# A change to a kernel

A Trainium2 kernel in raw Bass. Each change is traced through the code before it is run; then its result is given, and at the end why.

## The inputs

From the reference program:

~~~python
D_MODEL = 1024
BATCH = 1
SEQ = 256
DEPTH = 2
HEAD_DIM = 64
N_Q_HEADS = 8
N_KV_HEADS = 2
GQA_GROUP = N_Q_HEADS // N_KV_HEADS
WINDOW = 128
ROPE_THETA = 10000.0
RET_HEADS = 4
RET_QK_DIM = 128
RET_V_DIM = 2 * RET_QK_DIM
RET_CHUNK = 128
RET_THETA = 10000.0
D_FF = 4 * D_MODEL
EPS = 1e-6
ATT_Q = N_Q_HEADS * HEAD_DIM
ATT_KV = N_KV_HEADS * HEAD_DIM
RET_QK = RET_HEADS * RET_QK_DIM
RET_V = RET_HEADS * RET_V_DIM
SPLIT_SIZES = (ATT_Q, ATT_KV, ATT_KV, RET_QK, RET_QK, RET_V, RET_V, D_MODEL, D_MODEL)
W_IN = sum(SPLIT_SIZES)
SPLIT_POINTS = tuple(int(v) for v in np.cumsum(SPLIT_SIZES)[:-1])
ATT_WIDTH = D_MODEL // 2
HEAD_DIM_2 = 128
ATT_HEADS = ATT_WIDTH // HEAD_DIM_2
ROT_DIM = HEAD_DIM_2 // 4
ROPE_THETA_2 = 500000.0
MOBA_BLOCK = 256
MOBA_TOPK = 3
Q_CHUNK = 128
POOL_WIDTH = D_MODEL // 2
POOL_WINDOWS = (2, 4, 8, 16)
POOL_GROUPS = len(POOL_WINDOWS)
POOL_GROUP_W = POOL_WIDTH // POOL_GROUPS
EVEN_IN = 4 * ATT_WIDTH + 2 * POOL_WIDTH
S5_STATE = 64
def setup_inputs(seed=0):
    out = dict(first_inputs(seed))
    for name, value in second_inputs(seed + 1).items():
        if name != "x":
            out[name + "_2"] = value
    return out
def setup_inputs(seed=0):
    import zlib
    import numpy as np
    out = dict(_drawn_inputs(seed))
    spreads = {}
    factors = {'o_lam_re_2': 8.0,
     'o_b_re_2': 2.979,
     'o_b_im_2': 3.315,
     'o_c_re_2': 2.919,
     'o_c_im_2': 3.127,
     'o_glu_b_2': 8.0,
     'o_ln_b_2': 8.0}
    for name, (base, spread) in spreads.items():
        noise = np.random.default_rng([zlib.crc32(name.encode()), seed]).standard_normal(out[name].shape)
        drawn = base * np.exp(spread * noise) if base else spread * noise
        out[name] = jnp.asarray(drawn.astype(out[name].dtype))
    for name, factor in factors.items():
        out[name] = (out[name] * factor).astype(out[name].dtype)
    return out
~~~

## The kernel

This version passes the check below. Parts that the changes do not touch are left out, as marked.

~~~python
from contextlib import ExitStack
import concourse.bass as bass
import numpy as np
from concourse import mybir
F32 = mybir.dt.float32
F32R = mybir.dt.float32r
ALU = mybir.AluOpType
ACT = mybir.ActivationFunctionType
AX_X = mybir.AxisListType.X
P = 128
D = 1024
SEQ = 256
DEPTH = 2
T = SEQ // P
KD = D // P
COLS = 512
KP = 4
# ... lines 18 to 21 left out
Q_HEADS = 8
KV_HEADS = 2
PAIRS = Q_HEADS // 2
RET_HEADS = 4
RET_QK = 128
RET_V = 256
BLOCK = 32
BLOCKS = P // BLOCK
# ... lines 30 to 44 left out
TWO_PI = 6.2831850
# ... lines 46 to 58 stand in the diff
ARENA = 19968
# ... lines 60 to 68 stand in the diff
E_OUT_PIECE = E_PIECE + 12
# ... lines 70 to 91 left out
SPLIT_RING = 3
# ... lines 93 to 98 stand in the diff
    f = np.float32
# ... lines 100 to 104 left out
    half = HEAD // 2
# ... lines 106 to 117 left out
    before = np.where(part[None, :] > part[:, None], 0.0, NEG)
# ... lines 119 to 130 left out
    at, where = 0, {}
# ... lines 132 to 136 left out
def build_program(nc, ins, consts, where, out):
    ctx = ExitStack()
    with ctx:
        def sb(name, shape, dt=F32):
            return ctx.enter_context(nc.sbuf_tensor(name, shape, dt))
        def sem(name):
            return ctx.enter_context(nc.semaphore(name))
# ... lines 144 to 155 left out
        hT_hi, hT_lo = hT[:, :, 0, :], hT[:, :, 1, :]
        uT_at = nc.sbuf_base
        uT_hi = sb("uT_hi", [P, KD, SEQ], F32R)
        uT_lo = sb("uT_lo", [P, KD, SEQ], F32R)
# ... lines 160 to 174 left out
        arena_at = nc.sbuf_base
        arena = sb("arena", [P, STACK_AT + 4 * HALF * CONV_SPAN])
# ... lines 177 to 188 left out
        ret_ss = sb("ret_ss", [P, T, RET_HEADS])
        ret_ms = sb("ret_ms", [P, T, RET_HEADS])
        ret_rstd = sb("ret_rstd", [P, T, RET_HEADS])
# ... lines 192 to 218 left out
        def area(start, *shape):
            n = int(np.prod(shape))
            assert start + n <= ARENA, (start, shape)
            v = arena[:, start:start + n]
            if len(shape) == 2:
                return v.rearrange("p (a b) -> p a b", a=shape[0])
            if len(shape) == 3:
                return v.rearrange("p (a b c) -> p a b c", a=shape[0], b=shape[1])
            return v
        z_ret = area(0, T, 2 * RET_HEADS * RET_QK)
        z_att = area(2048, T, 768)
        z_rv = area(3584, T, D)
        z_rg = area(5632, T, D)
        z_ga = area(7680, T, D)
        z_gb = area(9728, T, D)
        aqT = area(11776, PAIRS, SEQ)
# ... lines 235 to 242 stand in the diff
        a_moved = area(15360, T * BLOCKS, A_SLOTS * BLOCK)
# ... lines 244 to 249 stand in the diff
        relu_buf = area(16384, 2, 512)
# ... lines 251 to 296 left out
        bank = ctx.enter_context(nc.psum_tensor("bank", [P, 8, 512], F32))
        OUT = [bank[:, 0, :], bank[:, 1, :]]
        YA_BANKS = [bank[:, i, :] for i in (2, 5)]
# ... lines 300 to 306 left out
        UP = [bank[:, i, :] for i in (0, 1, 6, 7)]
        UP_PAIR = [bank[:, 2 * i:2 * i + 2, :] for i in (0, 3)]
        ROWS_T = [bank[:, i, :] for i in (6, 7, 3, 4)]
        ACC = [[bank[:, 2, :], bank[:, 3, :]], [bank[:, 4, :], bank[:, 5, :]]]
# ... lines 311 to 332 left out
        out_free = [sem(f"out_free{i}") for i in range(2)]
# ... lines 334 to 348 left out
        turned_lo = sem("turned_lo")
# ... lines 350 to 356 left out
        aT_ready = sem("aT_ready")
        tanh_ready = sem("tanh_ready")
# ... lines 359 to 361 left out
        scores_read = sem("scores_read")
# ... lines 363 to 369 left out
        oT_hi = sem("oT_hi")
        oT_lo = sem("oT_lo")
        s_far_done = sem("s_far_done")
        s_far_ready = sem("s_far_ready")
        ret_done = sem("ret_done")
        ret_sq = sem("ret_sq")
# ... lines 376 to 381 stand in the diff
        up_hi = sem("up_hi")
# ... lines 383 to 460 left out
        def square_piece(w, c, half):
            return w.rearrange("(k p) n -> p k n", p=P)[:, half * KP:half * KP + KP, c * COLS:(c + 1) * COLS]
# ... lines 463 to 474 stand in the diff
            if n < O_OUT_USE:
                return GLU_PIECE + n - GLU_USE
            return O_OUT_PIECE + 2 * (n - O_OUT_USE) + 1
        def stat_count(n, t):
            if n in (2 * DEPTH + 2, 2 * DEPTH + 3):
# ... lines 480 to 486 stand in the diff
            else:
# ... lines 488 to 493 left out
        def rotate_pairs(eng, o, l, t, tmp, between=lambda part: None):
            for g in (RQ, RK):
                eng.wait_ge(out_free[t], l * USES + g + 1)
# ... lines 497 to 544 left out
        def _(sp):
# ... lines 546 to 567 left out
            def load(piece):
                if n[0] == 4:
                    small_inputs()
                    sp.dma_start(const[:, FIRST_TABLES:], consts[:, FIRST_TABLES:]).then_inc(const_landed, 16)
                p = n[0]
                if p == O_PIECE + 6:
                    sp.wait_ge(s5_turned, 4)
                elif RAW_SLOTS[p] in RAW_SLOTS[:p]:
                    piece_split(sp, raw_before(p))
                if p == 0:
                    for k in range(2):
                        sp.dma_start(raw[:, 0, k:k + 1, :], piece[:, k:k + 1, :]).then_inc(first_landed[k], 16)
                    sp.dma_start(raw[:, 0, KP // 2:KP, :], piece[:, KP // 2:KP, :]).then_inc(raw_landed[0], 16)
                    rows_of_x(1, x_landed)
                elif p == 1:
                    sp.dma_start(raw[:, 1, 0:KP // 2, :], piece[:, 0:KP // 2, :]).then_inc(second_landed, 16)
                    sp.dma_start(raw[:, 1, KP // 2:KP, :], piece[:, KP // 2:KP, :]).then_inc(raw_landed[1], 16)
                else:
                    sp.dma_start(raw_at(p)[:, :, 0:piece.shape[2]], piece).then_inc(raw_landed[RAW_SLOTS[p]], 16)
                n[0] += 1
            def store_rows(dst, src, done):
                sp.dma_start(dst, src).then_inc(done, 16)
            def fetch_blocks(dst, src, done):
                for b in range(BLOCKS):
                    at = slice(b * BLOCK, (b + 1) * BLOCK)
                    sp.dma_start(dst[at, :, :], src.rearrange("(u q) (b x) -> b q u x", q=BLOCK, b=BLOCKS)[b]).then_inc(done, 16)
            def blocks_moved(l, piece):
# ... lines 595 to 601 left out
                if piece == 14:
                    sp.wait_ge(rope_done[0], l + 1)
                    store_rows(a_bounce[0:P, :], a_rows[:, 0, :], a_stored[0])
                if piece == 15:
                    sp.wait_ge(rope_done[1], l + 1)
                    store_rows(a_bounce[P:2 * P, :], a_rows[:, 1, :], a_stored[1])
# ... lines 608 to 624 stand in the diff
                            sp.wait_ge(out_free[t], l * USES + USE_UP)
# ... lines 626 to 680 left out
        def _(pe):
# ... lines 682 to 686 left out
            def products(parts, start, stop, shared=False, rows_hi=None, rows_lo=None, amid=None):
                for i, (dst, a_hi, a_lo, b_hi, b_lo, rows_moving) in enumerate(parts):
                    first, last_one = start and i == 0, stop and i == len(parts) - 1
                    if rows_hi is not None:
                        rows_hi(i)
                    pe.matmul(dst, a_hi, b_hi, start=first, stop=False, skip_group_check=shared)
                    if rows_lo is None:
                        pe.matmul(dst, a_hi, b_lo, start=False, stop=False, skip_group_check=shared)
                        mm = pe.matmul(dst, a_lo, b_hi, start=False, stop=last_one, skip_group_check=shared)
                    elif rows_moving:
                        pe.matmul(dst, a_lo, b_hi, start=False, stop=False, skip_group_check=shared)
                    else:
                        pe.matmul(dst, a_hi, b_lo, start=False, stop=False, skip_group_check=shared)
                    if i == 1 and amid is not None:
                        amid()
                if rows_lo is not None:
                    for i, (dst, a_hi, a_lo, b_hi, b_lo, rows_moving) in enumerate(parts):
                        rows_lo(i)
                        last_one = stop and i == len(parts) - 1
                        if rows_moving:
                            mm = pe.matmul(dst, a_hi, b_lo, start=False, stop=last_one, skip_group_check=shared)
                        else:
                            mm = pe.matmul(dst, a_lo, b_hi, start=False, stop=last_one, skip_group_check=shared)
                return mm
# ... lines 711 to 725 left out
            def rows_turned(turn, k0):
                def wait(ready):
                    return lambda i: pe.wait_ge(ready, 4 * turn + (k0 + i) // 2 + 1) if i % 2 == 0 else None
                return {"rows_hi": wait(turned_hi), "rows_lo": wait(turned_lo)}
# ... lines 730 to 856 left out
            def turn_rows(src, ready, need, groups=((0,), (1,), (2, 3)), tiles=range(T)):
                for banks in groups:
                    for t in tiles:
                        for i in banks:
                            pe.wait_ge(ready(t), need(t, i))
                            for k in (2 * i, 2 * i + 1):
                                c = (k % 2) * SEQ + t * P
                                last = pe.transpose(ROWS_T[i][:, c:c + P], src[:, t, k * P:(k + 1) * P], ident)
                            if t == T - 1:
                                last.then_inc(turned, 1)
# ... lines 867 to 878 left out
            def window(l, g):
# ... lines 880 to 891 left out
                if g == 6:
                    pe.wait_ge(s_ret_ready, 2 * l + 1)
# ... lines 894 to 903 stand in the diff
                    for e, rows_e, kv in heads:
                        pe.matmul(bank[:, 6 + e, 0:P], aqT[rows_e, i, 0:P], akT[rows_e, kv, 0:P], start=True, stop=True)
                    for e, rows_e, kv in heads:
# ... lines 907 to 936 stand in the diff
                        for e in range(2):
                            kv = (2 * i + e) // (Q_HEADS // KV_HEADS)
                            v_at = slice(640 + kv * HEAD, 640 + (kv + 1) * HEAD)
# ... lines 940 to 955 stand in the diff
                s = [(p0 + i) % SPLIT_RING for i in range(2)]
# ... lines 957 to 963 stand in the diff
                    return pe.matmul(UP[j][:, 0:SEQ], w_lo[:, s[i], kk, at[j]], hT_hi[:, i * KP + kk, :], start=False,
                                     stop=(i == 1 and kk == KP - 1), skip_group_check=True)
                def upper_first():
                    parts = [(UP[0][:, 0:SEQ], w_hi[:, s[0], kk, at[0]], w_lo[:, s[0], kk, at[0]], hT_hi[:, kk, :], hT_lo[:, kk, :], True)
# ... lines 968 to 974 stand in the diff
# ... lines 975 to 1057 left out
            def mlp_down(l, f):
                pe.wait_ge(up_lo, 2 * (l * F_GROUPS + f + 1))
                for c in range(2):
# ... lines 1061 to 1063 left out
                    for t in range(T):
                        at = slice(t * P, (t + 1) * P)
                        k0 = (f % 2) * HALF
                        parts = [(ACC[t][c], uT_hi[:, k0 + j, at], uT_lo[:, k0 + j, at], w_hi[:, s, j, :], w_lo[:, s, j, :], False)
# ... lines 1068 to 1075 left out
            for l in range(DEPTH):
# ... lines 1077 to 1080 left out
                else:
                    turn_rows(x, lambda t: x_mlp, lambda t, i: 4 * (l - 1) + 2 * (i // 2) + t + 1)
                for g in range(W_IN_GROUPS):
                    if l == 0 and g == 1:
# ... lines 1085 to 1107 stand in the diff
                mlp_up(l, 1)
# ... lines 1109 to 1119 left out
            for i in range(4):
                for j in (2 * i, 2 * i + 1):
                    for t in range(T):
                        c = (j % 2) * SEQ + t * P
                        src = (zq, zk)[j // ATT2_HEADS][:, t, (j % ATT2_HEADS) * P:(j % ATT2_HEADS + 1) * P]
# ... lines 1125 to 1295 left out
        def _(act):
# ... lines 1297 to 1306 left out
            def step(p):
                split(p + AHEAD)
# ... lines 1309 to 1320 left out
            def turn_hi(ph, gain=None, scale=1.0, banks=range(4)):
                for i in banks:
                    act.wait_ge(turned, 4 * ph + i + 1)
                    if gain is None:
                        last = act.activation(hT_hi[:, 2 * i:2 * i + 2, :], ROWS_T[i].rearrange("p (k t) -> p k t", k=2), copy, scale=scale)
                    else:
                        for k in (2 * i, 2 * i + 1):
                            last = act.activation(hT_hi[:, k, :], ROWS_T[i][:, (k % 2) * SEQ:(k % 2 + 1) * SEQ], copy,
                                                  scale=vec[:, gain + k:gain + k + 1])
                    last.then_inc(turned_hi, 1)
# ... lines 1331 to 1344 left out
            for k in range(2, 4):
                last = act.activation(hT_hi[:, k, :], ROWS_T[1][:, (k % 2) * SEQ:(k % 2 + 1) * SEQ], copy,
                                      scale=vec[:, V_MIX + k:V_MIX + k + 1])
# ... lines 1348 to 1358 left out
            act.activation(w_hi[:, 1, KP // 2:KP, :], raw[:, 1, KP // 2:KP, :], copy).then_inc(hi_ready, 1)
# ... lines 1360 to 1364 left out
            def vectors_turned():
                act.wait_ge(vec_turned, 3)
                act.activation(vec[:, V_MLP:], bank[:, 5, V_MLP:V_ROWS], copy).then_inc(vec_ready, 1)
                act.activation(s5_dt[:, :], bank[:, 4, 0:S5_TILES], ACT.Exp).then_inc(vec_ready, 1)
                act.wait_ge(vec_ready, 3)
# ... lines 1370 to 1401 stand in the diff
                    return rstd[:, 2 * l, t:t + 1]
                def half(t):
                    return half_rstd[:, l, t:t + 1]
                if g == RQ:
                    for t in range(T):
# ... lines 1407 to 1410 left out
                        act.activation(z_ret[:, t, 0:512], OUT[t], copy, scale=full(t)).then_inc(out_free[t], 1)
# ... lines 1412 to 1428 left out
            def mlp_upper(l, f):
                for b in range(2):
# ... lines 1431 to 1434 left out
                    if f >= 2:
                        act.wait_ge(piece_used, l * PIECES + DOWN_PIECE[f - 2] + 2)
                    k = (f % 2) * HALF + 2 * b
                    act.activation(uT_hi[:, k:k + 2, :].rearrange("p k t -> p (k t)"), sq_buf[:, b, :], copy).then_inc(up_hi, 1)
# ... lines 1439 to 1466 stand in the diff
                for f in range(2):
# ... lines 1468 to 1470 left out
                for f in range(F_GROUPS):
# ... lines 1472 to 1474 left out
                    if l == DEPTH - 1 and f in (F_GROUPS - 3, F_GROUPS - 2):
                        act.wait_ge(s5_angles, 2)
                        table = (s5_sin, s5_cos)[f - (F_GROUPS - 3)][:, :, :].rearrange("p s t -> p (s t)")
                        act.activation(table, table, ACT.Sin, scale=TWO_PI).then_inc(s5_tables, 1)
# ... lines 1479 to 1490 left out
            def gained_squares(t, c):
                act.wait_ge(xg_ready, 2 * t + c + 1)
                act.activation(final_junk[:, 2 * t + c, :], xg[:, t, c * COLS:(c + 1) * COLS], ACT.Square, scale=D ** -0.5,
                               accum_out=ssq[:, fin + 1, t, c:c + 1]).then_inc(sq_done[t], 1)
# ... lines 1495 to 1642 left out
        def _(dve):
# ... lines 1644 to 1652 left out
            def step(p):
                split(p + AHEAD)
# ... lines 1655 to 1658 left out
            def turn_lo(ph, gain=None, scale=1.0, banks=range(4)):
                for i in banks:
                    dve.wait_ge(turned_hi, 4 * ph + i + 1)
                    for k in (2 * i, 2 * i + 1):
                        last = dve.scalar_tensor_tensor(
                            out=hT_lo[:, k, :], in0=ROWS_T[i][:, (k % 2) * SEQ:(k % 2 + 1) * SEQ],
                            scalar=scale if gain is None else vec[:, gain + k:gain + k + 1],
                            in1=hT_hi[:, k, :].bitcast(F32), op0=ALU.mult, op1=ALU.subtract)
                    last.then_inc(turned_lo, 1)
# ... lines 1668 to 1690 left out
            def half_lower(p, half, upper, count, done):
                k = slice(half * KP // 2, (half + 1) * KP // 2)
                dve.wait_ge(upper, count)
                dve.tensor_tensor(w_lo[:, p, k, :], raw[:, p, k, :], w_hi[:, p, k, :].bitcast(F32), ALU.subtract).then_inc(done, 1)
# ... lines 1695 to 1697 left out
            turn_lo(0, gain=V_MIX, banks=(2,))
            half_lower(1, 1, hi_ready, 2, lo_ready)
            turn_lo(0, gain=V_MIX, banks=(3,))
            def spread_dt():
# ... lines 1702 to 1708 stand in the diff
                    dve.wait_ge(probs_turned, n)
                for e in range(2):
                    ins_ = dve.scalar_tensor_tensor(out=probs[:, e, :], in0=bank[:, 6 + e, 0:384], scalar=float(HEAD) ** -0.5,
                                                    in1=tab("window"), op0=ALU.mult, op1=ALU.add)
                    if e == 0:
                        order.mark(ins_)
                ins_.then_inc(scores_read, 1)
                order.settle()
                dve.wait_ge(scores_read, n + 1)
                order.mark(dve.tensor_reduce(top[:, :, 0], probs[:, :, 0:P], AX_X, ALU.max))
                order.link(dve.tensor_reduce(top[:, :, 1], probs[:, :, P:3 * P], AX_X, ALU.max))
                s = sink[:, l, 2 * i:2 * i + 2].unsqueeze(2).broadcast_to([P, 2, T])
# ... lines 1721 to 1726 stand in the diff
                for e in range(2):
                    for t in range(T):
# ... lines 1729 to 1743 stand in the diff
            def window(l, g):
                if g == 1:
# ... lines 1746 to 1748 left out
                    rotate_pairs(dve, order, l, 0, z_ga, between=lambda part: step(l * PIECES + 2 * AQ + 1 + part))
# ... lines 1750 to 1777 stand in the diff
                dve.scalar_tensor_tensor(out=z[:, t, at], in0=z[:, t, at], scalar=1.0, in1=banks[t],
                                         op0=ALU.add, op1=ALU.mult).then_inc(out_free[t], 1)
            def mlp_square(l, f):
                n = l * USES + USE_UP + f
                for b in range(2):
# ... lines 1783 to 1786 left out
                    dve.tensor_tensor(halves, UP_PAIR[b][:, :, 0:SEQ], halves, ALU.add).then_inc(out_free[b], 1)
                    dve.wait_ge(out_free[b], n + 1)
# ... lines 1789 to 1838 left out
            def add_mlp(l, t, c):
                at = slice(c * COLS, (c + 1) * COLS)
                return dve.scalar_tensor_tensor(out=x[:, t, at], in0=ACC[t][c], scalar=rstd2[:, l, t:t + 1], in1=x[:, t, at],
                                                op0=ALU.mult, op1=ALU.add)
# ... lines 1843 to 1849 stand in the diff
                else:
# ... lines 1851 to 1854 left out
                dve.tensor_scalar(half_rstd[:, l, :], rstd[:, 2 * l, :], 0.5, None, ALU.mult).then_inc(half_ready, 1)
# ... lines 1856 to 1867 stand in the diff
                        spread_dt()
                    if g != 4:
                        window(l, g - 1)
                    if g != AQ:
                        step(p + 2 * g + 1)
                    if g in (RG0, RG1):
                        for t in range(T):
# ... lines 1875 to 1898 stand in the diff
                    for t in range(T):
# ... lines 1900 to 1906 stand in the diff
# ... lines 1907 to 2351 left out
    arrays, ins = {}, {}
# ... lines 2353 to 2357 left out
        ins[name] = nc.dram_tensor(f"in_{name}", a.shape, mybir.dt.from_np(a.dtype), kind="ExternalInput").ap()
# ... lines 2359 to 2365 left out
~~~

## The check

Each version is built for the chip and then run in the instruction-level simulator with its race detector on. The run must end, and the outputs must be finite and agree with the reference within bounds. A version can fail by a data race, a semaphore race, a deadlock, NaN or inf, wrong values, a read of memory that it has not written, or a refusal by the build. The simulator fills memory that was never written with NaN and refuses most reads of bytes that still belong to an earlier tile. The race detector takes semaphore waits and drains, with what follows from them, as order. Queue order serves between TensorE's matmuls and transposes, except in the row-tile case below; on another engine it does not order a compute instruction's write after an earlier compute instruction's read, whatever the distance. It also counts as data races, when nothing orders them, two engines on one PSUM bank and 32-partition quadrant, reads included; two matmuls from different row tiles of one tiling mode into one bank and quadrant; and two Pool instructions in which different Q7 cores both read or both write the same 16 partitions, the cores being counted from each operand's start partition. A wait on an engine's compute instruction covers its earlier compute instructions. Most reads of SBUF or PSUM bytes last written under another tensor's name are refused, padding included.

## Change 1, to the kernel above

~~~diff
--- before.py
+++ after.py
@@ -46,13 +46,15 @@
 TO_TURNS = float(np.float32(1.0 / (2.0 * np.pi)))
 ROUND = 12582912.0
 NEG = -1e30
+SCORES_AT, PROBS_AT, VALUES_AT = 7, 8, 9
+RET_BANKS = ((2, 5), (4, 3))
 RQ, RK, AQ, AKV, RV0, RV1, RG0, RG1, GA0, GA1, GB0, GB1 = range(12)
 W_IN_START = (768, 1280, 0, 512, 1792, 2304, 2816, 3328, 3840, 4352, 4864, 5376)
 W_IN_GROUPS = len(W_IN_START)
 AKV_WIDTH = 256
-PIECE_A = 2 * W_IN_GROUPS
-PIECE_B = PIECE_A + 2
-PIECE_O = PIECE_B + 4
+PIECE_B = 2 * W_IN_GROUPS
+PIECE_A = PIECE_B + 4
+PIECE_O = PIECE_A + 2
 PIECE_MLP = PIECE_O + 4
 UP_PIECE = [PIECE_MLP] + [PIECE_MLP + 4 * f - 2 for f in range(1, F_GROUPS)]
 DOWN_PIECE = [PIECE_MLP + 4 + 4 * f for f in range(F_GROUPS - 1)] + [PIECE_MLP + 4 * F_GROUPS - 2]
@@ -60,9 +62,9 @@
 RAW_THIRD = 8192
 STACK_AT = 19580
 PIECES = PIECE_MLP + 4 * F_GROUPS
-USE_YA = W_IN_GROUPS
-USE_YB = USE_YA + 2
-USE_O = USE_YB + 2
+USE_YB = W_IN_GROUPS
+USE_YA = USE_YB + 2
+USE_O = USE_YA + 2
 USE_UP = USE_O + 2
 USES = USE_UP + F_GROUPS
 E_PIECE = DEPTH * PIECES
@@ -93,6 +95,8 @@
 AHEAD = 2
 V_MIX, V_MLP, V_LRE, V_LIM, V_PSC, V_D, V_GLUB, V_LNG, V_LNB, V_ROWS = (
     0, 16, 32, 48, 64, 68, 72, 80, 84, 88)
+PHASES = 3
+X_PHASE, M_PHASE, MLP_PHASE = range(PHASES)
 KEPT_TABLES = ("ident", "minus_half", "odd_group_row", "odd_group_state", "stacked_eye")
 LATE_TABLES = ("causal", "att2_cos", "att2_sin", "pool_first")
 def shape_constants():
@@ -235,8 +239,12 @@
         akT = area(12800, KV_HEADS, SEQ)
         rqT = area(13312, RET_HEADS, SEQ)
         rkT = area(14336, RET_HEADS, SEQ)
-        s_far = area(15360, RET_HEADS * P)
-        s_ret = area(15872, T, RET_HEADS * P)
+        s_far = area(1024, RET_HEADS * P)
+        s_ret = area(0, T, RET_HEADS * P)
+        h_moved = area(3584, T * BLOCKS, RET_V)
+        r_rows = area(13312, KD, SEQ)
+        o_hi = nc.alloc_sbuf_tensor_at("o_hi", [P, PAIRS, SEQ], F32R, offset=arena_at)
+        o_lo = nc.alloc_sbuf_tensor_at("o_lo", [P, PAIRS, SEQ], F32R, offset=arena_at + PAIRS * SEQ * 4)
         rT = area(13312, 2 * RET_HEADS, SEQ)
         aT = area(11776, PAIRS + KV_HEADS, SEQ)
         r_moved = area(5632, T * BLOCKS, 2 * RET_HEADS * BLOCK)
@@ -244,6 +252,7 @@
         a_rows = area(16896, T, BLOCKS * A_SLOTS * BLOCK)
         r_bounce = nc.dram_tensor("r_bounce", [T * P, 2 * RET_HEADS * RET_QK], F32, kind="Internal").ap()
         a_bounce = nc.dram_tensor("a_bounce", [T * P, BLOCKS * A_SLOTS * BLOCK], F32, kind="Internal").ap()
+        h_bounce = nc.dram_tensor("h_bounce", [T * P, D], F32, kind="Internal").ap()
         probs = area(18432, 2, 384)
         probsT = area(19200, 2, 384)
         rg_tanh = z_ga[:, :, 0:512]
@@ -376,6 +385,11 @@
         ret_mean = sem("ret_mean")
         ret_scale = sem("ret_scale")
         r_ready = sem("r_ready")
+        h_stored = sem("h_stored")
+        h_blocks = sem("h_blocks")
+        r_turned = sem("r_turned")
+        r_hi = sem("r_hi")
+        r_lo = sem("r_lo")
         m_ready = sem("m_ready")
         up_half = sem("up_half")
         up_sq = sem("up_sq")
@@ -463,12 +477,14 @@
         def last_piece(n):
             l, u = divmod(n, USES)
             if l < DEPTH:
+                if u < USE_YB:
+                    return l * PIECES + 2 * u + 1
                 if u < USE_YA:
-                    return l * PIECES + 2 * u + 1
-                if u < USE_YB:
+                    return l * PIECES + PIECE_B + 2 * (u - USE_YB) + 1
+                if u < USE_O:
                     return l * PIECES + PIECE_A + u - USE_YA
                 if u < USE_UP:
-                    return l * PIECES + PIECE_B + 2 * (u - USE_YB) + 1
+                    return l * PIECES + PIECE_O + 2 * (u - USE_O) + 1
                 return l * PIECES + UP_PIECE[u - USE_UP] + 1
             if n < GLU_USE:
                 return E_PIECE + 2 * (n - E_USE) + 1
@@ -480,7 +496,7 @@
                 return T * (2 * DEPTH + 1) + 2 * t + n - 2 * DEPTH - 1
             return T * (n if n <= 2 * DEPTH else n - 1) + t + 1
         def tile_turns(m, t, i):
-            return 4 * 4 * DEPTH + 2 * T * m + 2 * t + i + 1
+            return 4 * PHASES * DEPTH + 2 * T * m + 2 * t + i + 1
         def piece_split(eng, p):
             if p in POOL_PIECES:
                 eng.wait_ge(lo_pool_ready, POOL_PIECES.index(p) + 1)
@@ -608,17 +624,28 @@
                     for t in range(T):
                         sp.wait_ge(a_stored[t], 16 * (l + 1))
                         fetch_blocks(a_moved[:, t * BLOCKS:(t + 1) * BLOCKS, :], a_bounce[t * P:(t + 1) * P, :], a_blocks)
+                if piece == 23:
+                    for t in range(T):
+                        sp.wait_ge(r_ready, 2 * l + t + 1)
+                        store_rows(h_bounce[t * P:(t + 1) * P, :], h[:, t, :], h_stored)
+            def row_blocks_piece(w, c, half):
+                return w.rearrange("(p k) n -> p k n", p=P)[:, half * KP:half * KP + KP, c * COLS:(c + 1) * COLS]
             for l in range(DEPTH):
                 for g in range(W_IN_GROUPS):
                     for half in range(2):
                         load(w_in_piece(l, g, half))
                         blocks_moved(l, 2 * g + half)
                 for c in range(2):
+                    for half in range(2):
+                        load(row_blocks_piece(ins["w_b"][l], c, half))
+                        if c == half == 0:
+                            sp.wait_ge(h_stored, 16 * T * (l + 1))
+                            fetch_blocks(h_moved, h_bounce, h_blocks)
+                for c in range(2):
                     load(square_piece(ins["w_a"][l], c, 0))
-                for w in ("w_b", "w_out"):
-                    for c in range(2):
-                        for half in range(2):
-                            load(square_piece(ins[w][l], c, half))
+                for c in range(2):
+                    for half in range(2):
+                        load(square_piece(ins["w_out"][l], c, half))
                 for f in range(-2, F_GROUPS):
                     if l == DEPTH - 1 and f == 0:
                         for t in range(T):
@@ -894,10 +921,16 @@
                     for hd in range(RET_HEADS):
                         last = pe.matmul(bank[:, 3, hd * P:(hd + 1) * P], rkT[:, hd, 0:P], rqT[:, hd, P:SEQ], start=True, stop=True)
                     last.then_inc(s_far_done, 1)
-                    pe.wait_ge(aT_ready, l + 1)
-                if 6 <= g < 6 + PAIRS:
-                    i = g - 6
+                    for hd in range(RET_HEADS):
+                        last = pe.matmul(bank[:, RET_BANKS[0][hd // 2], (hd % 2) * RET_V:(hd % 2 + 1) * RET_V],
+                                         s_ret[:, 0, hd * P:(hd + 1) * P], z_rv[:, 0, hd * RET_V:(hd + 1) * RET_V],
+                                         start=True, stop=True)
+                    last.then_inc(ret_done, 1)
+                if SCORES_AT <= g < SCORES_AT + PAIRS:
+                    i = g - SCORES_AT
                     n = l * PAIRS + i
+                    if i == 0:
+                        pe.wait_ge(aT_ready, l + 1)
                     if n:
                         pe.wait_ge(scores_read, n)
                     heads = [(e, slice(e * HEAD, (e + 1) * HEAD), (2 * i + e) // (Q_HEADS // KV_HEADS)) for e in range(2)]
@@ -907,30 +940,34 @@
                         last = pe.matmul(bank[:, 6 + e, P:3 * P], aqT[rows_e, i, P:SEQ], akT[rows_e, kv, :],
                                          start=True, stop=True)
                     last.then_inc(scores_done, 1)
-                if g == 10:
-                    pe.wait_ge(scores_read, l * PAIRS + PAIRS)
+                if g == 7:
+                    pe.wait_ge(s_far_ready, l + 1)
                     for hd in range(RET_HEADS):
-                        last = pe.matmul(bank[:, 6 + hd // 2, (hd % 2) * RET_V:(hd % 2 + 1) * RET_V],
-                                         s_ret[:, 0, hd * P:(hd + 1) * P], z_rv[:, 0, hd * RET_V:(hd + 1) * RET_V],
-                                         start=True, stop=True)
+                        dst = bank[:, RET_BANKS[1][hd // 2], (hd % 2) * RET_V:(hd % 2 + 1) * RET_V]
+                        pe.matmul(dst, s_ret[:, 1, hd * P:(hd + 1) * P], z_rv[:, 1, hd * RET_V:(hd + 1) * RET_V],
+                                  start=True, stop=False)
+                        last = pe.matmul(dst, s_far[:, hd * P:(hd + 1) * P], z_rv[:, 0, hd * RET_V:(hd + 1) * RET_V],
+                                         start=False, stop=True)
                     last.then_inc(ret_done, 1)
-                if 7 <= g < 7 + PAIRS:
-                    n = l * PAIRS + g - 7
+                if PROBS_AT <= g < PROBS_AT + PAIRS:
+                    n = l * PAIRS + g - PROBS_AT
                     pe.wait_ge(probs_ready, n + 1)
-                    if g > 7:
+                    if g == PROBS_AT:
+                        pe.wait_ge(r_ready, 2 * l + 1)
+                    else:
                         pe.wait_ge(probsT_even, n)
                         pe.wait_ge(probsT_odd, n)
                     for e in range(2):
                         for b in range(3):
                             last = pe.transpose(bank[:, (2, 5)[e], b * P:(b + 1) * P], probs[:, e, b * P:(b + 1) * P], ident)
                     last.then_inc(probs_turned, 1)
-                if 8 <= g < 8 + PAIRS:
-                    i = g - 8
+                if VALUES_AT <= g < VALUES_AT + PAIRS:
+                    i = g - VALUES_AT
                     n = l * PAIRS + i
                     pe.wait_ge(probsT_even, n + 1)
                     pe.wait_ge(probsT_odd, n + 1)
                     if i == 0:
-                        pe.wait_ge(s_far_ready, l + 1)
+                        pe.wait_ge(r_ready, 2 * l + T)
                     else:
                         pe.wait_ge(oT_lo, n)
                     for t, to, b in ((0, slice(0, SEQ), slice(0, 2 * P)), (1, slice(P, SEQ), slice(2 * P, 3 * P))):
@@ -940,16 +977,6 @@
                             last = pe.matmul(bank[e * HEAD:(e + 1) * HEAD, 3, to], z_att[:, t, v_at],
                                              probsT[:, e, b], start=(t == 0), stop=(t == 1), skip_group_check=True)
                     last.then_inc(pv_done, 1)
-                if g == 11:
-                    for hd in range(RET_HEADS):
-                        if hd == 2:
-                            pe.wait_ge(oT_lo, l * PAIRS + PAIRS)
-                        dst = bank[:, (4, 3)[hd // 2], (hd % 2) * RET_V:(hd % 2 + 1) * RET_V]
-                        pe.matmul(dst, s_ret[:, 1, hd * P:(hd + 1) * P], z_rv[:, 1, hd * RET_V:(hd + 1) * RET_V],
-                                  start=True, stop=False)
-                        last = pe.matmul(dst, s_far[:, hd * P:(hd + 1) * P], z_rv[:, 0, hd * RET_V:(hd + 1) * RET_V],
-                                         start=False, stop=True)
-                    last.then_inc(ret_done, 1)
             def mlp_up(l, f):
                 n, p0 = l * USES + USE_UP + f, l * PIECES + UP_PIECE[f]
                 at = [slice(j * P, (j + 1) * P) for j in range(HALF)]
@@ -957,7 +984,7 @@
                 def both(i, j, kk):
                     k = i * KP + kk
                     if f == 0 and j == 0 and kk % 2 == 0:
-                        pe.wait_ge(turned_lo, 4 * (4 * l + 3) + k // 2 + 1)
+                        pe.wait_ge(turned_lo, 4 * (PHASES * l + MLP_PHASE) + k // 2 + 1)
                     pe.matmul(UP[j], w_hi[:, s[i], kk, at[j]], hT[:, k, :, :].rearrange("p e t -> p (e t)"),
                               start=(i == kk == 0), stop=False, skip_group_check=True)
                 def remainder(i, j, kk):
@@ -968,7 +995,7 @@
                              for kk in range(KP)]
                     piece_ready(p0)
                     out_ready(n, 0)
-                    products(parts, True, False, shared=True, **rows_turned(4 * l + 3, 0))
+                    products(parts, True, False, shared=True, **rows_turned(PHASES * l + MLP_PHASE, 0))
                     out_ready(n, 1)
                 def blocks_of(i, blocks):
                     for j in blocks:
@@ -1085,23 +1112,25 @@
                         second_group()
                     elif l or g:
                         tokens_out(l * USES + g, l * PIECES + 2 * g, 2, hT_hi, hT_lo,
-                                   width=AKV_WIDTH if g == AKV else COLS, turn=4 * l if g == 0 else None)
+                                   width=AKV_WIDTH if g == AKV else COLS, turn=PHASES * l + X_PHASE if g == 0 else None)
                     window(l, g)
+                pe.wait_ge(r_hi, l + 1)
+                pe.wait_ge(r_lo, l + 1)
+                for c in range(2):
+                    tokens_out(l * USES + USE_YB + c, l * PIECES + PIECE_B + 2 * c, 2, uT_hi, uT_lo)
+                    if c == 0:
+                        window(l, W_IN_GROUPS)
                 pe.wait_ge(oT_lo, PAIRS * (l + 1))
-                tokens_out(l * USES + USE_YA, l * PIECES + PIECE_A, 1, uT_hi, uT_lo)
-                tokens_out(l * USES + USE_YA + 1, l * PIECES + PIECE_A + 1, 1, uT_hi, uT_lo, banks=YA_BANKS,
+                tokens_out(l * USES + USE_YA, l * PIECES + PIECE_A, 1, o_hi, o_lo)
+                tokens_out(l * USES + USE_YA + 1, l * PIECES + PIECE_A + 1, 1, o_hi, o_lo, banks=YA_BANKS,
                            banks_free=lambda: pe.wait_ge(probsT_odd, l * PAIRS + PAIRS))
-                turn_rows(h, lambda t: r_ready, lambda t, i: 2 * l + t + 1)
-                for c in range(2):
-                    tokens_out(l * USES + USE_YB + c, l * PIECES + PIECE_B + 2 * c, 2, hT_hi, hT_lo,
-                               turn=4 * l + 1 if c == 0 else None)
                 def turn_sum(groups, tiles=range(T)):
                     turn_rows(h, lambda t: m_ready, lambda t, i: 4 * l + 2 * (i // 2) + t + 1, groups=groups, tiles=tiles)
                 turn_sum(((0,), (1,)))
                 turn_sum(((2, 3),), tiles=(0,))
                 for c in range(2):
                     tokens_out(l * USES + USE_O + c, l * PIECES + PIECE_O + 2 * c, 2, hT_hi, hT_lo,
-                               turn=4 * l + 2 if c == 0 else None,
+                               turn=PHASES * l + M_PHASE if c == 0 else None,
                                amid=(lambda: turn_sum(((2, 3),), tiles=(1,))) if c == 0 else None)
                 turn_rows(x, lambda t: out_free[t], lambda t, i: l * USES + USE_O + i // 2 + 1)
                 mlp_up(l, 0)
@@ -1370,32 +1399,32 @@
             def window(l, g):
                 if l == 0 and g == 1:
                     vectors_turned()
-                if 7 <= g < 7 + PAIRS:
-                    n = l * PAIRS + g - 7
+                if PROBS_AT <= g < PROBS_AT + PAIRS:
+                    n = l * PAIRS + g - PROBS_AT
                     act.wait_ge(probs_turned, n + 1)
                     if n:
                         act.wait_ge(pv_done, n)
                     act.activation(probsT[:, 0, :], bank[:, 2, 0:384], copy).then_inc(probsT_even, 1)
-                if 8 <= g < 8 + PAIRS:
-                    i = g - 8
+                if VALUES_AT <= g < VALUES_AT + PAIRS:
+                    i = g - VALUES_AT
                     act.wait_ge(pv_done, l * PAIRS + i + 1)
-                    act.activation(uT_hi[:, i, :], bank[:, 3, 0:SEQ], copy).then_inc(oT_hi, 1)
-                if 6 <= g < 6 + PAIRS:
-                    n = l * PAIRS + g - 6
+                    act.activation(o_hi[:, i, :], bank[:, 3, 0:SEQ], copy).then_inc(oT_hi, 1)
+                if g in (6, 7):
+                    t = g - 6
+                    act.wait_ge(ret_done, 2 * l + t + 1)
+                    for hd in range(RET_HEADS):
+                        src = bank[:, RET_BANKS[t][hd // 2], (hd % 2) * RET_V:(hd % 2 + 1) * RET_V]
+                        last = act.activation(h[:, t, hd * RET_V:(hd + 1) * RET_V], src, ACT.Square,
+                                              accum_out=ret_ss[:, t, hd:hd + 1])
+                    last.then_inc(ret_sq, 1)
+                if SCORES_AT <= g < SCORES_AT + PAIRS:
+                    n = l * PAIRS + g - SCORES_AT
                     act.wait_ge(top_ready, n + 1)
                     for e in range(2):
                         for t in range(T):
                             p_at = probs[:, e, 0:P] if t == 0 else probs[:, e, P:3 * P]
                             act.activation(p_at, p_at, ACT.Exp, bias=neg_top[:, e, t:t + 1], accum_out=den[:, e, t:t + 1])
                     act.activation(sink_exp[:, :, :], sink_gap[:, :, :], ACT.Exp).then_inc(exp_done, 1)
-                if g in (10, 11):
-                    t = g - 10
-                    act.wait_ge(ret_done, 2 * l + t + 1)
-                    for hd in range(RET_HEADS):
-                        src = bank[:, ((6, 7), (4, 3))[t][hd // 2], (hd % 2) * RET_V:(hd % 2 + 1) * RET_V]
-                        last = act.activation(h[:, t, hd * RET_V:(hd + 1) * RET_V], src, ACT.Square,
-                                              accum_out=ret_ss[:, t, hd:hd + 1])
-                    last.then_inc(ret_sq, 1)
             def group_out(l, g):
                 n = l * USES + g
                 def full(t):
@@ -1439,28 +1468,33 @@
             for l in range(DEPTH):
                 p = l * PIECES
                 if l:
-                    turn_hi(4 * l, gain=V_MIX + KD * l)
+                    turn_hi(PHASES * l + X_PHASE, gain=V_MIX + KD * l)
                     for t in range(T):
                         squares(2 * l, t, 1)
                 for g in range(W_IN_GROUPS):
                     if l or g:
                         step(p + 2 * g)
                     window(l, g - 1)
+                    if g == W_IN_GROUPS - 1:
+                        act.wait_ge(r_turned, l + 1)
+                        act.activation(uT_hi[:, :, :], r_rows, copy).then_inc(r_hi, 1)
                     if g != RQ:
                         step(p + 2 * g + 1)
                     group_out(l, g)
                 window(l, W_IN_GROUPS - 1)
-                step(p + PIECE_A)
-                step(p + PIECE_A + 1)
-                turn_hi(4 * l + 1)
-                for i in range(4):
+                step(p + PIECE_B)
+                step(p + PIECE_B + 1)
+                window(l, W_IN_GROUPS)
+                for i in range(2, 4):
                     step(p + PIECE_B + i)
-                turn_hi(4 * l + 2, scale=0.5)
+                for i in range(2):
+                    step(p + PIECE_A + i)
+                turn_hi(PHASES * l + M_PHASE, scale=0.5)
                 for c in range(2):
                     step(p + PIECE_O + 2 * c)
                     step(p + PIECE_O + 2 * c + 1)
                     if c == 1:
-                        turn_hi(4 * l + 3, gain=V_MLP + KD * l)
+                        turn_hi(PHASES * l + MLP_PHASE, gain=V_MLP + KD * l)
                     for t in range(T):
                         act.wait_ge(out_free[t], l * USES + USE_O + c + 1)
                         squares(2 * l + 1, t, c)
@@ -1702,7 +1736,7 @@
                 dve.wait_ge(ldt_landed, 16)
                 dve.tensor_copy(dt_rows[:, :, :], log_dt[:, :].unsqueeze(2).broadcast_to([S5_TILES, 2, S5_STATE]))\
                    .then_inc(dt_spread, 1)
-            def softmax(l, i):
+            def softmax(l, i, between=lambda: None):
                 n = l * PAIRS + i
                 dve.wait_ge(scores_done, n + 1)
                 if n:
@@ -1721,6 +1755,7 @@
                 order.link(dve.tensor_tensor(top[:, :, :], top[:, :, :], s, ALU.max))
                 order.mark(dve.tensor_scalar(neg_top[:, :, :], top[:, :, :], -1.0, None, ALU.mult))
                 dve.tensor_tensor(sink_gap[:, :, :], s, top[:, :, :], ALU.subtract).then_inc(top_ready, 1)
+                between()
                 dve.wait_ge(exp_done, n + 1)
                 order.link(dve.tensor_tensor(den_all[:, :, :], den[:, :, :], sink_exp[:, :, :], ALU.add))
                 order.link(dve.reciprocal(inv_den[:, :, :], den_all[:, :, :]))
@@ -1729,15 +1764,19 @@
                         p_at = probs[:, e, 0:P] if t == 0 else probs[:, e, P:3 * P]
                         last = dve.tensor_scalar(p_at, p_at, inv_den[:, e, t:t + 1], None, ALU.mult)
                 last.then_inc(probs_ready, 1)
-            def retention_out(l, t):
+            def retention_mean(l, t):
                 dve.wait_ge(ret_sq, 2 * l + t + 1)
                 dve.tensor_scalar(ret_ms[:, t, :], ret_ss[:, t, :], 4.0 / RET_V, 4.0 * EPS, ALU.mult, ALU.add).then_inc(ret_mean, 1)
+            def retention_rows(l, t):
                 dve.wait_ge(ret_scale, 2 * l + t + 1)
+                dve.wait_ge(out_free[t], l * USES + RG1 + 1)
                 for hd in range(RET_HEADS):
                     at = slice(hd * RET_V, (hd + 1) * RET_V)
-                    src = bank[:, ((6, 7), (4, 3))[t][hd // 2], (hd % 2) * RET_V:(hd % 2 + 1) * RET_V]
-                    last = dve.scalar_tensor_tensor(out=h[:, t, at], in0=src, scalar=ret_rstd[:, t, hd:hd + 1],
-                                                    in1=z_rg[:, t, at], op0=ALU.mult, op1=ALU.mult)
+                    src = bank[:, RET_BANKS[t][hd // 2], (hd % 2) * RET_V:(hd % 2 + 1) * RET_V]
+                    last = dve.scalar_tensor_tensor(out=h[:, t, at].rearrange("p (s f) -> p f s", f=BLOCK),
+                                                    in0=src.rearrange("p (f s) -> p f s", f=BLOCK), scalar=ret_rstd[:, t, hd:hd + 1],
+                                                    in1=z_rg[:, t, at].rearrange("p (f s) -> p f s", f=BLOCK),
+                                                    op0=ALU.mult, op1=ALU.mult)
                 last.then_inc(r_ready, 1)
             def turn_blocks(dst, src, slots):
                 return dve.transpose(dst.rearrange("p s (u q) -> p u s q", q=BLOCK), src.rearrange("p u (s f) -> p u s f", s=slots))
@@ -1750,28 +1789,30 @@
                 if g == 3:
                     rotate_halves(dve, order, l, 0, z_ga)
                 if g == 5:
-                    dve.wait_ge(aT_ready, l + 1)
                     for n in range(T):
                         dve.wait_ge(s_ret_done, 2 * l + n + 1)
                         dve.tensor_tensor(s_ret[:, n, :], bank[:, 3 + n, :], tab("decay"), ALU.mult).then_inc(s_ret_ready, 1)
                 if g == 6:
                     dve.wait_ge(s_far_done, l + 1)
                     dve.tensor_tensor(s_far, bank[:, 3, :], tab("decay_far"), ALU.mult).then_inc(s_far_ready, 1)
-                if 7 <= g < 7 + PAIRS:
-                    n = l * PAIRS + g - 7
+                    retention_mean(l, 0)
+                if PROBS_AT <= g < PROBS_AT + PAIRS:
+                    n = l * PAIRS + g - PROBS_AT
                     dve.wait_ge(probs_turned, n + 1)
                     if n:
                         dve.wait_ge(pv_done, n)
                     dve.tensor_copy(probsT[:, 1, :], bank[:, 5, 0:384]).then_inc(probsT_odd, 1)
-                if 8 <= g < 8 + PAIRS:
-                    i = g - 8
+                if VALUES_AT <= g < VALUES_AT + PAIRS:
+                    i = g - VALUES_AT
                     dve.wait_ge(oT_hi, l * PAIRS + i + 1)
-                    dve.tensor_tensor(uT_lo[:, i, :], bank[:, 3, 0:SEQ], uT_hi[:, i, :].bitcast(F32), ALU.subtract)\
+                    dve.tensor_tensor(o_lo[:, i, :], bank[:, 3, 0:SEQ], o_hi[:, i, :].bitcast(F32), ALU.subtract)\
                        .then_inc(oT_lo, 1)
-                if 6 <= g < 6 + PAIRS:
-                    softmax(l, g - 6)
-                if g == 10:
-                    retention_out(l, 0)
+                if g == 7:
+                    retention_rows(l, 0)
+                if SCORES_AT <= g < SCORES_AT + PAIRS:
+                    softmax(l, g - SCORES_AT, between=(lambda: retention_mean(l, 1)) if g == 7 else lambda: None)
+                if g == 7:
+                    retention_rows(l, 1)
             def gated(c, z, n, t, banks=OUT):
                 whole(dve, n, t)
                 at = slice(c * COLS, (c + 1) * COLS)
@@ -1843,7 +1884,7 @@
             for l in range(DEPTH):
                 p = l * PIECES
                 if l:
-                    turn_lo(4 * l, gain=V_MIX + KD * l)
+                    turn_lo(PHASES * l + X_PHASE, gain=V_MIX + KD * l)
                 if l:
                     for t in range(T):
                         row_mean(2 * l, t)
@@ -1856,12 +1897,15 @@
                 for g in range(W_IN_GROUPS):
                     if g == 4:
                         window(l, g - 1)
-                    if g == 6:
+                    if g == SCORES_AT:
                         dve.wait_ge(a_blocks, 16 * T * BLOCKS * (l + 1))
                         turn_blocks(aT, a_moved, A_SLOTS).then_inc(aT_ready, 1)
                     if g == 5:
                         dve.wait_ge(r_blocks, 16 * BLOCKS * (l + 1))
                         turn_blocks(rT, r_moved, 2 * RET_HEADS).then_inc(rT_ready, 1)
+                    if g == W_IN_GROUPS - 1:
+                        dve.wait_ge(h_blocks, 16 * BLOCKS * (l + 1))
+                        turn_blocks(r_rows, h_moved, KD).then_inc(r_turned, 1)
                     if g != AKV and (l or g):
                         step(p + 2 * g)
                     if l == 0 and g == 1:
@@ -1875,24 +1919,25 @@
                             dve.wait_ge(tanh_ready, 4 * l + 2 * (g - RG0) + t + 1)
                             dve.scalar_tensor_tensor(out=z_rg[:, t, (g - RG0) * COLS:(g - RG0 + 1) * COLS], in0=rg_tanh[:, t, :],
                                                      scalar=1.0, in1=OUT[t], op0=ALU.add, op1=ALU.mult).then_inc(out_free[t], 1)
+                dve.wait_ge(r_hi, l + 1)
+                dve.tensor_tensor(uT_lo[:, :, :], r_rows, uT_hi[:, :, :].bitcast(F32), ALU.subtract).then_inc(r_lo, 1)
                 window(l, W_IN_GROUPS - 1)
-                for c in range(2):
-                    step(p + PIECE_A + c)
-                    if c == 0:
-                        retention_out(l, 1)
-                    for t in range(T):
-                        gated(c, z_ga, l * USES + USE_YA + c, t, banks=(OUT, YA_BANKS)[c])
-                turn_lo(4 * l + 1)
                 for c in range(2):
                     step(p + PIECE_B + 2 * c)
                     step(p + PIECE_B + 2 * c + 1)
-                    n = l * USES + USE_YB + c
                     for t in range(T):
-                        gated(c, z_gb, n, t)
+                        gated(c, z_gb, l * USES + USE_YB + c, t)
+                    if c == 0:
+                        window(l, W_IN_GROUPS)
+                for c in range(2):
+                    step(p + PIECE_A + c)
+                    n = l * USES + USE_YA + c
+                    for t in range(T):
+                        gated(c, z_ga, n, t, banks=(OUT, YA_BANKS)[c])
                         dve.wait_ge(out_free[t], n + 1)
                         at = slice(c * COLS, (c + 1) * COLS)
                         dve.tensor_tensor(h[:, t, at], z_ga[:, t, at], z_gb[:, t, at], ALU.add).then_inc(m_ready, 1)
-                turn_lo(4 * l + 2, scale=0.5)
+                turn_lo(PHASES * l + M_PHASE, scale=0.5)
                 for c in range(2):
                     step(p + PIECE_O + 2 * c)
                     step(p + PIECE_O + 2 * c + 1)
@@ -1900,7 +1945,7 @@
                         whole(dve, l * USES + USE_O + c, t)
                         at = slice(c * COLS, (c + 1) * COLS)
                         dve.tensor_tensor(x[:, t, at], OUT[t], x[:, t, at], ALU.add).then_inc(out_free[t], 1)
-                turn_lo(4 * l + 3, gain=V_MLP + KD * l)
+                turn_lo(PHASES * l + MLP_PHASE, gain=V_MLP + KD * l)
                 for t in range(T):
                     row_mean(2 * l + 1, t)
                 dve.wait_ge(mean_ready, stat_count(2 * l + 1, T - 1))
~~~

### Trace

1. Hunks, in order.
- Constants: SCORES_AT 7, PROBS_AT 8, VALUES_AT 9, RET_BANKS; w_b pieces and uses now precede w_a (PIECE_B 24, PIECE_A 28, PIECE_O 30, PIECE_MLP 34; USE_YB 12, USE_YA 14, USE_O 16). PHASES = 3.
- Arena: `s_ret` at 0..1024, `s_far` at 1024..1536, `h_moved` at 3584..5632, `r_rows` at 13312..15360; `o_hi`/`o_lo` are named tensors over floats 0..1024 and 1024..2048. New DRAM `h_bounce`, five new semaphores.
- `last_piece` and `tile_turns` follow the new order.
- SP: stores `h`, fetches `h_moved`, loads w_b with p-major rows.
- PE: retention at g 6 and 7; attention one window later; the retention transposes are gone.
- ACT and DVE: the same moves, `r_hi`/`r_lo`, permuted retention rows, a window 12.

2. Index algebra of the new route. `retention_rows` writes h column hd*256 + s*32 + f from value column hd*256 + f*8 + s. `fetch_blocks` gives h_moved[b*32+q, u, x] = h[u*32+q, b*256+x]. `turn_blocks(r_rows, h_moved, KD)` turns 32x32 blocks, so r_rows[b*32+f, s, u*32+q] holds value column b*256 + 8f + s = 8(32b+f) + s, that is 8p + k. The weight view `"(p k) n -> p k n"` takes row 8p + k. For p=33, k=2 both sides name row 266. Shapes: h_moved is [128, 8, 256], the DRAM source per b is [32, 8, 256], the result [128, 8, 256]. They agree.

3. Does `s_ret` at 0 overwrite a `z_ret` that is still being read? DVE writes it in window(5), run in iteration 6. In iteration 5 DVE passed `dve.wait_ge(r_blocks, 16 * BLOCKS * (l + 1))`, which needs the fetched rows of both tiles. Rotation and row stores precede that fetch. The dropped `aT_ready` wait protected the bytes of `a_moved` at 15360, which `s_ret` and `s_far` no longer touch.

4. Are PSUM banks 2 and 5 free for the first retention at g=6, and 4 and 3 at g=7? In layer 1, `turn_rows(x, lambda t: x_mlp, ...)` waits up to 4(l-1)+4, so every ACC bank has been drained. At g=6 `s_ret_ready` 2l+1 shows bank 3 read before the far scores overwrite it. At g=7 `pe.wait_ge(s_far_ready, l + 1)` covers DVE's earlier reads of banks 3 and 4, since it increments on a later DVE instruction. Each accumulation is two consecutive matmuls, so hd=1's start flag finds hd=0 finished; the Trainium skill on PSUM says such a flag clears bits over the bank, not data.

5. The readers of those banks. ACT squares 2 and 5 after `ret_done` 2l+1; DVE reads them only after `ret_scale` 2l+1, which follows `ret_mean` and hence `ret_sq`. PE transposes probabilities into 2 and 5 at g=8 after `pe.wait_ge(r_ready, 2 * l + 1)`. Bank 3 for values at g=9 waits `r_ready` 2l+2. Nobody is left on either pair.

6. `z_rv` is now read at g=6 rather than 10. Its last group is RV1, use 5; the g=6 projection reuses the two OUT banks and must wait for that use to be freed. The body of `tokens_out` is left out, but its `out_ready(n, t)` form appears in `mlp_up`. `z_rg` gets an explicit `dve.wait_ge(out_free[t], l * USES + RG1 + 1)`; DVE made that increment in iteration 7, rows run in iteration 8.

7. Window 7 as a possible circle. PE: scores 0, then s_far_ready, then ret_done 2. DVE in iteration 8: rows(0), scores_done 1, top_ready 1, then `between` waits ret_sq 2. ACT: ret_done 2, squares, ret_sq 2, then top_ready 1. PE needs nothing from the new waits, so the chain drains. `ret_scale` comes from unseen lines, whose engine and neighbours cannot be checked here.

8. DRAM trip. SP at piece 23 waits `r_ready` 2l+1 and 2l+2 and stores `h`; after piece 24 it waits `h_stored` 32(l+1), the full count of two DMAs, and fetches with four DMAs, so `h_blocks` 64(l+1) is full too. `h_moved` overwrites `z_rv` after PE's reads, ordered through ret_done and r_ready. DVE's later sum into `h` comes after its `h_blocks` wait, so after the store. Layer 1's store into `h_bounce` waits an r_ready that DVE gives after layer 0's `h_blocks`. Could piece 24 be stuck behind DVE's wait in iteration 11? DVE has done step(21), splitting piece 23; piece 24's raw slot held an older piece. It can load.

9. `r_rows` overwrites rqT/rkT after the far scores, long read. ACT waits `r_turned`, writes all of `uT_hi`, and DVE waits `r_hi` before `uT_lo`. PE waits both before w_b. The previous readers of `uT`, layer 0's down products, precede on PE's queue and reach ACT through the later chain. ACT does step(22), splitting piece 24, before waiting; pieces 22 and 23 were split in iteration 10, so PE's g=11 is not starved.

10. Tail, i=3. PE window(11): probs 3, values 2. ACT and DVE run window(11) without YB. PE runs YB0, then window(12), whose probsT 4 and oT_lo 3 come from window(11). ACT step(25) splits piece 27 into piece 24's ring slot, which YB0 releases. DVE gates YB0, then waits oT_hi 4, which ACT gives after pv_done 4. No circle appears.

11. `o_hi` is written in window 9 onward over `s_ret`. ACT first waits pv_done, later on PE than the last retention product; `o_lo` over `s_far` follows oT_hi. All four slices are written under the new name before `pe.wait_ge(oT_lo, PAIRS * (l + 1))`. In layer 1 RQ and RK rewrite all of `z_ret` through `arena` before it is read. F32R matches the old `uT` operands.

12. Counts. Three turns per layer give 12 increments; MLP phase of layer 1 ends at 4*5+4 = 24 = 4*PHASES*DEPTH. `last_piece`: use 12 gives 25, use 13 gives 27, 14 gives 28, 15 gives 29, 16 gives 31. Steps on ACT and DVE cover 24 to 33 once each. `m_ready` counts 4l+2c+t+1 as `turn_sum` expects. YA1 in banks 2 and 5 waits probsT_odd 4; probsT_even 4 was waited in window 12. Banks 3, 4, 6, 7 for `turn_sum` are past oT_lo, r_ready and scores_read.

13. Weighing. No printed line yields a fault. The residual doubt is in unseen parts: the `ret_scale` producer, other users of arena floats 0..2048, and stale phase numbers. The riskiest access is the `h_moved` DMA over `z_rv`, closed by the `r_ready` waits at piece 23. The forecast is a pass.

Verdict before the run: it passes the check (chance of passing: 77 in 100).

### Result

The version passed the check. It also gave the right result on a Trainium2 chip.

## Why change 1 passed

A near version failed with a data race:

~~~text
RaceCondition: Single-core race (core 0)
READ(arena) without proper synchronization with prior op WRITE(arena) which is DVE instruction #58, but this READ is only synchronized with DVE instructions through #56.
Prior Instruction I-7747 : DVE TensorScalarPtr wait:S[tanh_ready]>=3 out=[dt.float32@arena_set+6144:[[24124, 128], [1, 512]]] in=[dt.float32@arena_set+7680:[[24124, 128], [1, 512]], 1, dt.float32@bank_set:[[4096, 128], [1, 512]]] op0=AluOpType.add reverse0=False op1=AluOpType.mult reverse1=False apply_transpose=False is_tensor_scalar_addr=False is_scalar_tensor_tensor=True is_tensor_tensor_scan=False negate_second_output=False  update:S[out_free0]++1
[cut]
~~~

From that version to this one (the hunks that bear on the fault; 5 others are left out):

~~~diff
--- before.py
+++ after.py
@@ -1769,4 +1770,5 @@
             def retention_rows(l, t):
                 dve.wait_ge(ret_scale, 2 * l + t + 1)
+                dve.wait_ge(out_free[t], l * USES + RG1 + 1)
                 for hd in range(RET_HEADS):
                     at = slice(hd * RET_V, (hd + 1) * RET_V)
~~~

The easiest place to break was DVE's read of `z_rg` in `retention_rows(l, 0)`. It now runs in iteration 8, just after iteration 7's RG1 gating wrote the same bytes.

The near version's message names that write. `arena_set+6144` is 5632 + 512, so tile 0, second half of `z_rg`; `tanh_ready` 3 is layer 0, RG1, t = 0. The reader is cut off; likely it is hd 2 or 3 of `retention_rows(0, 0)`.

Its older wait, `ret_scale`, follows `retention_mean(l, 0)`. That ran in window 6, before the RG1 gating in iteration 7, so it could not cover DVE #58; #56 is likely that mean. The added `dve.wait_ge(out_free[t], l * USES + RG1 + 1)` waits for 8 in layer 0, the increment carried by the named write itself.

In the kernel before the change, `retention_out(l, 0)` sat at g = 10. The softmaxes of windows 7 to 9 came between, each with `dve.wait_ge(scores_read, n + 1)` on a later DVE increment.

The deciding rule is the check's: waits and drains give order, and DVE queue order does not. The Trainium skill's VectorE page likewise says the pipeline drain does not make a same-engine read-after-write safe, though one intervening DVE op removed the measured staleness.

The trace in hindsight. The forecast was right. Step 6 decided it: it quoted the `out_free[t]` wait and placed the increment in iteration 7 and the read in iteration 8, though it did not say that `ret_scale` alone falls short. Steps 6 to 9 lean in part on left-out lines: the body of `tokens_out`, the producer of `ret_scale`, the raw slots, and the split bodies. The pass settles, for the checker, step 13's doubts about `ret_scale`, arena floats 0 to 2048 and stale phase numbers; the chip run gave the right result too.

To carry over. When a consumer on VectorE is moved earlier, list the waits that used to lie between it and the same engine's write of its operand, and check that a remaining wait covers that write rather than an earlier instruction.
